# A change to a kernel

A Trainium2 kernel in Tile. Each change is traced through the code before it is run; then its result is given, and at the end why.

## The inputs

From the reference program:

~~~python
D_MODEL = 1024
BATCH = 1
SEQ = 1024
DEPTH = 2
MEM_LEN = 256
EPS = 1e-6
Q_BLOCK = 128
A_HEADS = 8
A_QK_DIM = 64
A_V_DIM = 2 * A_QK_DIM
A_WIDTH = A_HEADS * A_V_DIM
B_WIDTH = D_MODEL // 2
CONV_W = 3
C_HEADS = 12
C_DIM = 128
C_WIDTH = C_HEADS * C_DIM
X_HEADS = 4
X_DIM = 128
X_WIDTH = X_HEADS * X_DIM
EVEN_MIX = A_WIDTH + B_WIDTH + X_WIDTH
ODD_MIX = C_WIDTH + X_WIDTH
EVEN_IN = 4 * A_WIDTH + 4 * B_WIDTH + 2 * X_WIDTH
ODD_IN = 4 * C_WIDTH + C_HEADS + 2 * X_WIDTH
kernel_name = "hybrid_diffattn_shortconv_fox_memxattn"
_drawn_inputs = setup_inputs
def setup_inputs(seed: int = 0) -> dict:
    key = jax.random.key(seed)
    ks = jax.random.split(key, 32)
    it = iter(range(32))
    ne = (DEPTH + 1) // 2
    no = DEPTH // 2
    def nrm(shape, scale):
        return scale * jax.random.normal(ks[next(it)], shape, jnp.float32)
    def gain(shape):
        return 1.0 + 0.02 * jax.random.normal(ks[next(it)], shape, jnp.float32)
    return {
        "x": nrm((BATCH, SEQ, D_MODEL), 1.0),
        "mem": nrm((BATCH, MEM_LEN, D_MODEL), 1.0),
        "e_norm_g": gain((ne, D_MODEL)),
        "e_w_in": nrm((ne, D_MODEL, EVEN_IN), D_MODEL ** -0.5),
        "e_w_out": nrm((ne, EVEN_MIX, D_MODEL), EVEN_MIX ** -0.5),
        "e_a_q_norm_g": gain((ne, A_QK_DIM)),
        "e_a_k_norm_g": gain((ne, A_QK_DIM)),
        "e_a_lambda": nrm((ne, 4, A_QK_DIM), 0.1),
        "e_a_out_norm_g": gain((ne, A_V_DIM)),
        "e_b_conv_w": nrm((ne, CONV_W, B_WIDTH), CONV_W ** -0.5),
        "e_b_conv_b": nrm((ne, B_WIDTH), 0.02),
        "e_x_q_norm_g": gain((ne, X_DIM)),
        "e_x_k_norm_g": gain((ne, X_DIM)),
        "e_mem_norm_g": gain((ne, D_MODEL)),
        "e_w_mem_kv": nrm((ne, D_MODEL, 2 * X_WIDTH), D_MODEL ** -0.5),
        "o_norm_g": gain((no, D_MODEL)),
        "o_w_in": nrm((no, D_MODEL, ODD_IN), D_MODEL ** -0.5),
        "o_w_out": nrm((no, ODD_MIX, D_MODEL), ODD_MIX ** -0.5),
        "o_c_q_norm_g": gain((no, C_DIM)),
        "o_c_k_norm_g": gain((no, C_DIM)),
        "o_c_forget_b": 3.0 + nrm((no, C_HEADS), 0.5),
        "o_x_q_norm_g": gain((no, X_DIM)),
        "o_x_k_norm_g": gain((no, X_DIM)),
        "o_mem_norm_g": gain((no, D_MODEL)),
        "o_w_mem_kv": nrm((no, D_MODEL, 2 * X_WIDTH), D_MODEL ** -0.5),
    }
def setup_inputs(seed=0):
    import zlib
    import numpy as np
    out = dict(_drawn_inputs(seed))
    spreads = {}
    factors = {'e_norm_g': 3.353,
     'e_a_q_norm_g': 8.0,
     'e_a_k_norm_g': 8.0,
     'e_a_out_norm_g': 8.0,
     'e_b_conv_b': 8.0,
     'e_x_q_norm_g': 8.0,
     'e_x_k_norm_g': 8.0,
     'e_mem_norm_g': 8.0,
     'o_norm_g': 8.0,
     'o_c_q_norm_g': 8.0,
     'o_c_k_norm_g': 8.0,
     'o_x_q_norm_g': 8.0,
     'o_x_k_norm_g': 8.0,
     'o_mem_norm_g': 8.0}
    for name, (base, spread) in spreads.items():
        noise = np.random.default_rng([zlib.crc32(name.encode()), seed]).standard_normal(out[name].shape)
        drawn = base * np.exp(spread * noise) if base else spread * noise
        out[name] = __import__('jax').numpy.asarray(drawn.astype(out[name].dtype))
    for name, factor in factors.items():
        out[name] = (out[name] * factor).astype(out[name].dtype)
    return out
~~~

## The kernel

This version passes the check below.

~~~python
from contextlib import ExitStack, contextmanager
import concourse.bass as bass
import concourse.tile as tile
from concourse import mybir
from concourse.masks import make_identity
F32 = mybir.dt.float32
F32R = mybir.dt.float32r
AF = mybir.ActivationFunctionType
ALU = mybir.AluOpType
AX = mybir.AxisListType
PSUM = bass.MemoryType.PSUM
DRAM = bass.MemoryType.DRAM
P = 128
T = 1024
D = 1024
KC = D // P
NB = T // P
M = 256
EPS = 1e-6
NEG = -1.0e32
LAM_INIT = 0.2
DEFER = 2
QNB = 4
HP = 8000
AP = 4000
MENG = lambda nc: (nc.vector, nc.gpsimd)
def f32(ap):
    return ap.bitcast(F32)
class Trunk:
    def __init__(self, ctx, tc, io):
        self.tc, self.nc, self.io = tc, tc.nc, io
        nc = self.nc
        self.const = ctx.enter_context(tc.tile_pool(name="const", bufs=1))
        self.up = ctx.enter_context(tc.tile_pool(name="up", bufs=1))
        self.pa = ctx.enter_context(tc.tile_pool(name="pa", bufs=1))
        self.st = ctx.enter_context(tc.tile_pool(name="st", bufs=4))
        self.ps = ctx.enter_context(tc.tile_pool(name="ps", bufs=2, space=PSUM))
        self.dr = ctx.enter_context(tc.tile_pool(name="dr", bufs=1, space=DRAM))
        self.y_dr = [self.dr.tile([16 * P, T], F32, name=f"y_dr{i}") for i in range(2)]
        self.h_dr = self.dr.tile([T, D], F32, name="h_dr")
        self.xm = [self.dr.tile([4, P, 2, M], F32, name=f"xm{i}") for i in range(2)]
        self.on_dr = self.dr.tile([8, T], F32, name="on_dr")
        self.cum_dr = self.dr.tile([12, T], F32, name="cum_dr")
        self.ident = self.const.tile([P, P], F32, name="ident")
        make_identity(nc, self.ident)
        self.ones_r = self.const.tile([P, 2], F32R, name="ones_r")
        nc.vector.tensor_scalar(out=self.ones_r, in0=self.ident[:, :2], scalar1=0.0, scalar2=1.0, op0=ALU.mult, op1=ALU.add)
        self.neghalf = self.const.tile([P, 8], F32, name="neghalf")
        nc.vector.memset(self.neghalf, -0.5)
        self.queue, self.groups = [], 0
        self.attb, self.gorder = 3, (3, 2, 1, 0)
        self.wq_n, self.e1b, self.ptb = 384, 3, 2
    def params(self):
        nc, io = self.nc, self.io
        def col(name, src, n, reps=1):
            t = self.const.tile([P, 1], F32, name=name)
            for r in range(reps):
                nc.sync.dma_start(out=t[r * n:(r + 1) * n, :], in_=src.rearrange("a n -> n a"))
            return t
        def prod(name, a, b, s):
            t = self.const.tile([P, 1], F32, name=name)
            nc.vector.tensor_tensor(out=t, in0=a, in1=b, op=ALU.mult)
            nc.vector.tensor_scalar(out=t, in0=t, scalar1=s, scalar2=None, op0=ALU.mult)
            return t
        self.g_a = prod("g_a", col("aq", io["e_a_q_norm_g"], 64, 2), col("ak", io["e_a_k_norm_g"], 64, 2), 64.0 ** -0.5)
        self.g_c = prod("g_c", col("cq", io["o_c_q_norm_g"], P), col("ck", io["o_c_k_norm_g"], P), float(P) ** -0.5)
        self.g_x = [
            prod("g_x0", col("xq0", io["e_x_q_norm_g"], P), col("xk0", io["e_x_k_norm_g"], P), float(P) ** -0.5),
            prod("g_x1", col("xq1", io["o_x_q_norm_g"], P), col("xk1", io["o_x_k_norm_g"], P), float(P) ** -0.5),
        ]
        og = col("og", io["e_a_out_norm_g"], P)
        self.g_o = self.const.tile([P, 1], F32, name="g_o")
        nc.vector.tensor_scalar(out=self.g_o, in0=og, scalar1=0.5 * (1.0 - LAM_INIT), scalar2=None, op0=ALU.mult)
        self.lam = self.const.tile([P, 1], F32, name="lam")
        self.cw = self.const.tile([P, 4, 3], F32, name="cw")
        for k in range(3):
            nc.sync.dma_start(out=self.cw[:, :, k], in_=io["e_b_conv_w"][0, k].rearrange("(g p) -> p g", p=P))
        self.cb = self.const.tile([P, 4], F32, name="cb")
        nc.sync.dma_start(out=self.cb, in_=io["e_b_conv_b"][0].rearrange("(g p) -> p g", p=P))
        self.fb = self.const.tile([P, 12], F32, name="fb")
        nc.sync.dma_start(out=self.fb, in_=io["o_c_forget_b"].broadcast_to([P, 12]))
    def later(self, groups, fn):
        self.queue.append((self.groups + groups, fn))
    def tick(self):
        self.groups += 1
        while self.queue and self.queue[0][0] <= self.groups:
            self.queue.pop(0)[1]()
    def flush(self):
        while self.queue:
            self.queue.pop(0)[1]()
    def rstd(self, ms, n):
        nc = self.nc
        v = self.st.tile([P, 8], F32, name="rs_v")
        nc.gpsimd.tensor_scalar(out=v[:, :n], in0=ms, scalar1=EPS, scalar2=None, op0=ALU.add)
        r = self.st.tile([P, 8], F32, name="rs_r")
        nc.gpsimd.tensor_tensor(out=r[:, :n], in0=v[:, :n], in1=self.neghalf[:, :n], op=ALU.pow)
        return r[:, :n]
    def split(self, hi, lo, src, lo_eng):
        nc = self.nc
        nc.scalar.activation(out=hi, in_=src, func=AF.Copy)
        lo_eng.tensor_tensor(out=lo, in0=src, in1=f32(hi), op=ALU.subtract)
    def norm_block(self, src, gb, xn, dst_hi, dst_lo):
        nc = self.nc
        ms = self.st.tile([P, 8], F32, name="nb_ms")
        nc.scalar.activation(out=xn, in_=src, func=AF.Square, scale=1.0 / 32.0, accum_out=ms[:, 0:1])
        r = self.rstd(ms[:, 0:1], 1)
        nc.vector.scalar_tensor_tensor(out=xn, in0=src, scalar=r, in1=gb, op0=ALU.mult, op1=ALU.mult)
        for j in range(2):
            tp = self.ps.tile([P, 512], F32, name="pt", tag="t", bufs=3)
            for i in range(4):
                c = 4 * j + i
                nc.tensor.transpose(tp[:, i * P:(i + 1) * P], xn[:, c * P:(c + 1) * P], self.ident)
            tv = tp.rearrange("p (c t) -> p c t", c=4)
            o = 0
            while o < 4:
                (h, n), (l, _) = dst_hi.pop(0), dst_lo.pop(0)
                self.split(h, l, tv[:, o:o + n, :], nc.vector)
                o += n
    def new_u(self):
        self.u = [[self.up.tile([P, KC, 512], F32R, name=f"u{p}{h}", tag="u", bufs=4) for h in range(2)] for p in range(2)]
    def u_blk(self, part, tb):
        return self.u[part][tb // 4][:, :, (tb % 4) * P:(tb % 4 + 1) * P]
    def u_dst(self, tb):
        return [[(self.u_blk(p, tb)[:, 4 * j:4 * j + 4, :], 4) for j in range(2)] for p in range(2)]
    def token_unit(self, w, groups, lhs_hi, lhs_lo, nblk, post, lo_eng=None, together=False):
        nc = self.nc
        n = sum(c for _, c in groups)
        wh, wl = [], []
        per = 2 if 2 * n <= 512 else 1
        for k0 in range(0, KC, per):
            raw = self.pa.tile([P, 512], F32, name="raw", tag="raw", bufs=4)[:, :per * n].rearrange("p (a c) -> p a c", a=per)
            o = 0
            for c0, cn in groups:
                nc.sync.dma_start(out=raw[:, :, o:o + cn], in_=w[k0 * P:(k0 + per) * P, c0:c0 + cn].rearrange("(a p) c -> p a c", p=P))
                o += cn
            for i in range(per):
                hi = self.p1.tile([P, self.wq_n], F32R, name="wqh", tag="wqh", bufs=8)
                lo = self.p1.tile([P, self.wq_n], F32R, name="wql", tag="wql", bufs=8)
                self.split(hi[:, :n], lo[:, :n], raw[:, i, :], lo_eng[(k0 + i) % len(lo_eng)] if lo_eng else nc.gpsimd)
                wh.append(hi[:, :n])
                wl.append(lo[:, :n])
        step = nblk if together else 1
        for t0 in range(0, nblk, step):
            blks = [(tb, self.ps.tile([P, 512], F32, name="pd", tag="ds"[tb - t0], bufs=2), lhs_hi(tb), lhs_lo(tb)) for tb in range(t0, t0 + step)]
            for k in range(KC):
                h, l = wh[k], wl[k]
                for tb, ps, ah, al in blks:
                    nc.tensor.matmul(ps[:, :n], lhsT=ah(k), rhs=h, start=(k == 0), stop=False)
                    nc.tensor.matmul(ps[:, :n], lhsT=ah(k), rhs=l, start=False, stop=False)
                    nc.tensor.matmul(ps[:, :n], lhsT=al(k), rhs=h, start=False, stop=(k == KC - 1))
            for tb, ps, _, _ in blks:
                with self.tc.high_priority(HP):
                    post(tb, ps)
            self.tick()
    def u_lhs(self, part):
        def f(tb):
            blk = self.u_blk(part, tb)
            return lambda k: blk[:, k, :]
        return f
    def feature_unit(self, w, c0, post, halves=(0, 1)):
        nc = self.nc
        wh, wl = [], []
        for j in range(2):
            raw = self.pa.tile([P, 4, P], F32, name="rawf", tag="raw", bufs=4)
            nc.sync.dma_start(out=raw, in_=w[j * 512:(j + 1) * 512, c0:c0 + P].rearrange("(k p) c -> p k c", p=P))
            wh.append(self.pa.tile([P, 4, P], F32R, name="wfh", tag="wfh", bufs=3))
            wl.append(self.pa.tile([P, 4, P], F32R, name="wfl", tag="wfl", bufs=3))
            self.split(wh[j], wl[j], raw, nc.gpsimd)
        for half in halves:
            ps = self.ps.tile([P, 512], F32, name="pd", tag="d", bufs=2)
            uh, ul = self.u[0][half], self.u[1][half]
            for k in range(KC):
                h, l = wh[k // 4][:, k % 4, :], wl[k // 4][:, k % 4, :]
                nc.tensor.matmul(ps, lhsT=h, rhs=uh[:, k, :], start=(k == 0), stop=False)
                nc.tensor.matmul(ps, lhsT=l, rhs=uh[:, k, :], start=False, stop=False)
                nc.tensor.matmul(ps, lhsT=h, rhs=ul[:, k, :], start=False, stop=(k == KC - 1))
            with self.tc.high_priority(HP):
                post(half, ps)
            self.tick()
    def gate_unit(self, w, c0):
        nc = self.nc
        gate = self.p1.tile([P, T], F32, name="gate", tag="gate", bufs=1)
        def post(half, ps):
            self.gate_half(gate[:, half * 512:(half + 1) * 512], ps)
        self.feature_unit(w, c0, post)
        return gate
    def gate_half(self, out, ps):
        nc = self.nc
        th = self.pa.tile([P, 512], F32, name="th", tag="hs", bufs=3)
        nc.scalar.activation(out=th, in_=ps, func=AF.Tanh, scale=0.5)
        nc.vector.scalar_tensor_tensor(out=out, in0=th, scalar=1.0, in1=ps, op0=ALU.add, op1=ALU.mult)
    def evac(self, ps, n):
        raw = self.p1.tile([P, self.wq_n], F32, name="qr", tag="qr", bufs=QNB)
        self.nc.scalar.activation(out=raw[:, :n], in_=ps[:, :n], func=AF.Copy)
        return raw
    def qk_norm(self, x, ng, gs):
        nc = self.nc
        sq = self.p1.tile([P, 256], F32, name="sq", tag="sq", bufs=1)
        nc.scalar.activation(out=sq, in_=x[:, :256], func=AF.Square, scale=float(gs) ** -0.5)
        ms = self.st.tile([P, 8], F32, name="qk_ms")
        nc.vector.tensor_reduce(out=ms[:, :ng], in_=sq.rearrange("p (g c) -> p g c", g=ng), axis=AX.X, op=ALU.add)
        r = self.rstd(ms[:, :ng], ng)
        v = x[:, :256].rearrange("p (g c) -> p g c", g=ng)
        nc.vector.tensor_tensor(out=v, in0=v, in1=r.unsqueeze(2).broadcast_to([P, ng, gs]), op=ALU.mult)
        return x
    def qk_transpose(self, qns, dsts, col):
        nc = self.nc
        tp = self.ps.tile([P, 512], F32, name="pt", tag="t", bufs=3)
        for s in range(2):
            for i in range(2):
                nc.tensor.transpose(tp[:, s * 256 + i * P:s * 256 + (i + 1) * P], qns[i][:, s * P:(s + 1) * P], self.ident)
        for s, (hi, lo, g) in enumerate(dsts):
            src = tp[:, s * 256:(s + 1) * 256]
            h, l = (x[col // 512][:, col % 512:col % 512 + 256] for x in (hi, lo))
            if g is None:
                self.split(h, l, src, nc.vector)
            else:
                nc.scalar.activation(out=h, in_=src, func=AF.Copy, scale=g)
                nc.vector.scalar_tensor_tensor(out=l, in0=src, scalar=g, in1=f32(h), op0=ALU.mult, op1=ALU.subtract)
    def qk_transpose_pairs(self, qns, q, k, g, col):
        nc = self.nc
        tp = self.ps.tile([P, 512], F32, name="pt", tag="t", bufs=3)
        for s in range(2):
            for i in range(2):
                nc.tensor.transpose(tp[:, s * 256 + i * P:s * 256 + (i + 1) * P], qns[i][:, s * P:(s + 1) * P], self.ident)
        q1, q2, k1, k2, kl = (x[col // 512][:, col % 512:col % 512 + 256] for x in q + k)
        top, bot = slice(0, 64), slice(64, P)
        for qt, mine, other in ((q1, top, bot), (q2, bot, top)):
            src = tp[mine, 0:256]
            nc.scalar.activation(out=qt[mine, :], in_=src, func=AF.Copy, scale=g[mine, :])
            nc.vector.scalar_tensor_tensor(out=qt[other, :], in0=src, scalar=g[mine, :], in1=f32(qt[mine, :]), op0=ALU.mult, op1=ALU.subtract)
        for kt, mine, other in ((k1, top, bot), (k2, bot, top)):
            src = tp[mine, 256:512]
            nc.scalar.activation(out=kt[mine, :], in_=src, func=AF.Copy)
            nc.scalar.activation(out=kt[other, :], in_=src, func=AF.Copy)
            nc.vector.tensor_tensor(out=kl[mine, :], in0=src, in1=f32(kt[mine, :]), op=ALU.subtract)
    def att_half(self, name):
        return self.p1.tile([P, 512], F32R, name=name, tag=name, bufs=self.attb)
    def att_tiles(self, *names):
        r = [[None, None] for _ in names]
        for half in range(2):
            for i, n in enumerate(names):
                r[i][half] = self.att_half(n)
        return r
    def mem_kv(self, layer, mem, g, w):
        nc = self.nc
        gb = self.p1.tile([P, T + 4], F32, name="mgb", tag="c1", bufs=1)[:, :D]
        nc.sync.dma_start(out=gb, in_=g.broadcast_to([P, D]))
        um = [[self.p1.tile([P, 4, M], F32R, name="um", tag=t, bufs=n) for _ in range(2)] for t, n in (("E1", self.e1b), ("E2", 2))]
        for b in range(2):
            x = self.p1.tile([P, T], F32, name="mx", tag="E1", bufs=self.e1b)
            nc.sync.dma_start(out=x, in_=mem[b * P:(b + 1) * P, :])
            xn = self.p1.tile([P, T], F32, name="mxn", tag="bias", bufs=1)
            self.norm_block(x, gb, xn, *[[(t[:, :, b * P:(b + 1) * P], 4) for t in um[i]] for i in range(2)])
        def lhs(part):
            return lambda b: (lambda k: um[part][k // 4][:, k % 4, b * P:(b + 1) * P])
        for pr in range(2):
            qns = []
            def post_k(b, ps, pr=pr, qns=qns):
                qns.append(self.qk_norm(self.evac(ps, 256), 2, P))
                if b == 1:
                    tp = self.ps.tile([P, 512], F32, name="pt", tag="t", bufs=3)
                    for s in range(2):
                        for i in range(2):
                            nc.tensor.transpose(tp[:, s * 256 + i * P:s * 256 + (i + 1) * P], qns[i][:, s * P:(s + 1) * P], self.ident)
                    kt = self.pa.tile([P, 512], F32, name="mkt", tag="hs", bufs=3)
                    nc.scalar.activation(out=kt, in_=tp, func=AF.Copy)
                    for s in range(2):
                        nc.sync.dma_start(out=self.xm[layer][2 * pr + s, :, 0, :], in_=kt[:, s * 256:(s + 1) * 256])
            self.token_unit(w, [(pr * 256, 256)], lhs(0), lhs(1), 2, post_k, MENG(nc), True)
            def post_v(b, ps, pr=pr):
                vt = self.pa.tile([P, 512], F32, name="mvt", tag="hs", bufs=3)
                nc.scalar.activation(out=vt[:, :256], in_=ps[:, :256], func=AF.Copy)
                for s in range(2):
                    nc.sync.dma_start(out=self.xm[layer][2 * pr + s, :, 1, b * P:(b + 1) * P], in_=vt[:, s * P:(s + 1) * P])
            self.token_unit(w, [(512 + pr * 256, 256)], lhs(0), lhs(1), 2, post_v, MENG(nc), True)
    @staticmethod
    def chunks(kext):
        return [(0, kext)] if kext <= 512 else [(0, 512), (512, kext)]
    def scores(self, terms, qb, c0, c1):
        nc = self.nc
        ps = self.ps.tile([P, 512], F32, name="pss", tag="s", bufs=2)
        qs = slice(qb % 4 * P, (qb % 4 + 1) * P)
        n = c1 - c0
        for i, (q, k, rows) in enumerate(terms):
            nc.tensor.matmul(ps[:, :n], lhsT=q[qb // 4][rows, qs], rhs=k[c0 // 512][rows, c0 % 512:c0 % 512 + n],
                             start=(i == 0), stop=(i == len(terms) - 1))
        return ps[:, :n]
    @staticmethod
    def terms3(q, k):
        a = slice(0, P)
        return [(q[0], k[0], a), (q[0], k[1], a), (q[1], k[0], a)]
    def biased(self, terms, qb, bias, e, mx):
        nc = self.nc
        kext = (qb + 1) * P
        prev = -3.0e38
        ch = self.chunks(kext)
        for i, (c0, c1) in enumerate(ch):
            ps = self.scores(terms, qb, c0, c1)
            if i == len(ch) - 1:
                acc = mx
            else:
                acc = self.st.tile([P, 8], F32, name="mxp")[:, 0:1]
            nc.vector.tensor_tensor_reduce(out=e[:, c0:c1], in0=ps, in1=bias[:, c0:c1], scale=1.0, scalar=prev,
                                           op0=ALU.add, op1=ALU.max, accum_out=acc)
            prev = acc
    def pv(self, g, es, vh, vl, nkb, causal):
        nc = self.nc
        o = self.ps.tile([P, 512], F32, name="po", tag="o", bufs=1)
        for j in range(nkb // 2):
            pt = self.ps.tile([P, 512], F32, name="pt", tag="t", bufs=3)
            last = causal and 2 * j + 2 == nkb
            for kk in range(2):
                kb = 2 * j + kk
                for qi in range(2):
                    if last and kk == 1 and qi == 0:
                        continue
                    off = 256 if last and kk == 1 else kk * 256 + qi * P
                    nc.tensor.transpose(pt[:, off:off + P], es[qi][:, kb * P:(kb + 1) * P], self.ident)
            w = 384 if last else 512
            ph = self.p1.tile([P, 512], F32R, name="pth", tag="pth", bufs=self.ptb)
            pl = self.p1.tile([P, 512], F32R, name="ptl", tag="ptl", bufs=self.ptb)
            self.split(ph[:, :w], pl[:, :w], pt[:, :w], nc.vector)
            for kk in range(2):
                kb = 2 * j + kk
                if last and kk == 1:
                    src, dst = slice(256, 384), slice(128, 256)
                else:
                    src, dst = slice(kk * 256, (kk + 1) * 256), slice(0, 256)
                end = kb == nkb - 1
                nc.tensor.matmul(o[:, dst], lhsT=vh(kb), rhs=ph[:, src], start=(kb == 0), stop=False)
                nc.tensor.matmul(o[:, dst], lhsT=vl(kb), rhs=ph[:, src], start=False, stop=False)
                nc.tensor.matmul(o[:, dst], lhsT=vh(kb), rhs=pl[:, src], start=False, stop=end)
        return o[:, :256]
    def emit_y(self, layer, chunk, g, y):
        self.nc.sync.dma_start(out=self.y_dr[layer][chunk * P:(chunk + 1) * P, g * 256:(g + 1) * 256], in_=y)
    def gated_y(self, layer, chunk, g, o, gate):
        y = self.pa.tile([P, 256], F32, name="y", tag="y", bufs=2)
        self.nc.vector.scalar_tensor_tensor(out=y, in0=o, scalar=0.5, in1=gate[:, g * 256:(g + 1) * 256], op0=ALU.mult, op1=ALU.mult)
        self.emit_y(layer, chunk, g, y)
    def qkv_unit(self, w, cols, ng, gs, g, extra=None, pairs=False):
        nc = self.nc
        qh, ql, kh, kl, vh, vl = self.att_tiles("qh", "ql", "kh", "kl", "vh", "vl")
        kd = self.att_tiles("kd")[0] if pairs else None
        qns = []
        def post(tb, ps):
            raw = self.evac(ps, 384 if extra is None else 396)
            qns.append(self.qk_norm(raw, ng, gs))
            vs = slice(tb % 4 * P, (tb % 4 + 1) * P)
            self.split(vh[tb // 4][:, vs], vl[tb // 4][:, vs], raw[:, 256:384], nc.gpsimd)
            if extra is not None:
                extra[1](tb, raw)
            if tb % 2:
                if pairs:
                    self.later(DEFER, lambda: self.qk_transpose_pairs(qns[tb - 1:tb + 1], (qh, ql), (kh, kd, kl), g, (tb - 1) * P))
                else:
                    self.later(DEFER, lambda: self.qk_transpose(qns[tb - 1:tb + 1], [(qh, ql, g), (kh, kl, None)], (tb - 1) * P))
        groups = [(c, P) for c in cols]
        if extra is not None:
            groups.append(extra[0])
        self.token_unit(w, groups, self.u_lhs(0), self.u_lhs(1), NB, post)
        return (qh, ql), (kh, kd, kl) if pairs else (kh, kl), *[(lambda kb, v=v: v[kb // 4][:, kb % 4 * P:(kb % 4 + 1) * P]) for v in (vh, vl)]
    def lam_setup(self):
        nc, io = self.nc, self.io
        lp = self.pa.tile([P, 512], F32, name="lp", tag="hs", bufs=3)[:, :256].rearrange("p (b c) -> p b c", b=4)
        nc.sync.dma_start(out=lp, in_=io["e_a_lambda"].rearrange("a b c -> a (b c)").broadcast_to([P, 256]).rearrange("p (b c) -> p b c", b=4))
        lpm = self.pa.tile([P, 512], F32, name="lpm", tag="hs", bufs=3)[:, :128].rearrange("p (b c) -> p b c", b=2)
        nc.vector.tensor_tensor(out=lpm, in0=lp[:, 0::2, :], in1=lp[:, 1::2, :], op=ALU.mult)
        ls = self.st.tile([P, 8], F32, name="lsl")[:, :2]
        nc.vector.tensor_reduce(out=ls, in_=lpm, axis=AX.X, op=ALU.add)
        nc.scalar.activation(out=ls, in_=ls, func=AF.Exp)
        nc.vector.tensor_tensor(out=self.lam, in0=ls[:, 0:1], in1=ls[:, 1:2], op=ALU.subtract)
        nc.vector.tensor_scalar(out=self.lam, in0=self.lam, scalar1=LAM_INIT, scalar2=None, op0=ALU.add)
    def diff_head(self, h, w, between=None):
        qt, kt, vh, vl = self.qkv_unit(w, [h * P, 1024 + h * P, 2048 + h * P], 4, 64, self.g_a, pairs=True)
        top, bot, full = slice(0, 64), slice(64, P), slice(0, P)
        maps = ([(qt[0], kt[0], full), (qt[0], kt[2], top)], [(qt[1], kt[1], full), (qt[1], kt[2], bot)])
        gate = self.gate_unit(w, 3072 + h * P)
        self.flush()
        if between is not None:
            between()
        with self.tc.high_priority(AP):
            self.diff_attend(h, maps, vh, vl, gate)
    def diff_attend(self, h, maps, vh, vl, gate):
        nc = self.nc
        bias = self.bias
        nc.vector.tensor_scalar(out=bias, in0=bias, scalar1=0.5, scalar2=None, op0=ALU.mult)
        ms = self.st.tile([P, 8], F32, name="on_ms")
        for g in self.gorder:
            es = []
            for qb in (2 * g, 2 * g + 1):
                kext = (qb + 1) * P
                e1 = self.p1.tile([P, T], F32, name="e1", tag="E1", bufs=self.e1b)
                e2 = self.p1.tile([P, T], F32, name="e2", tag="E2", bufs=2)
                mx = self.st.tile([P, 8], F32, name="mx")
                win = bias[:, (NB - 1 - qb) * P:]
                self.biased(maps[0], qb, win, e1, mx[:, 0:1])
                self.biased(maps[1], qb, win, e2, mx[:, 1:2])
                nm = self.st.tile([P, 8], F32, name="nm")
                nc.vector.tensor_scalar(out=nm[:, :2], in0=mx[:, :2], scalar1=-1.0, scalar2=None, op0=ALU.mult)
                ls = self.st.tile([P, 8], F32, name="ls")
                for m, e in enumerate((e1, e2)):
                    nc.scalar.activation(out=e[:, :kext], in_=e[:, :kext], func=AF.Exp, bias=nm[:, m:m + 1], accum_out=ls[:, m:m + 1])
                rl = self.st.tile([P, 8], F32, name="rl")
                nc.vector.reciprocal(out=rl[:, :2], in_=ls[:, :2])
                nc.vector.tensor_tensor(out=rl[:, 2:3], in0=rl[:, 1:2], in1=self.lam, op=ALU.mult)
                nc.gpsimd.tensor_tensor(out=e2[:, :kext], in0=e2[:, :kext], in1=rl[:, 2:3].broadcast_to([P, kext]), op=ALU.mult)
                nc.vector.scalar_tensor_tensor(out=e1[:, :kext], in0=e1[:, :kext], scalar=rl[:, 0:1], in1=e2[:, :kext], op0=ALU.mult, op1=ALU.subtract)
                es.append(e1)
            o = self.pv(g, es, vh, vl, 2 * g + 2, True)
            gs = slice(g * 256, (g + 1) * 256)
            y = self.pa.tile([P, 256], F32, name="y", tag="y", bufs=2)
            nc.vector.scalar_tensor_tensor(out=y, in0=o, scalar=self.g_o, in1=gate[:, gs], op0=ALU.mult, op1=ALU.mult)
            self.emit_y(0, h, g, y)
            sq = self.pa.tile([P, 256], F32, name="osq", tag="y", bufs=2)
            nc.scalar.activation(out=sq, in_=o, func=AF.Square)
            sh = self.p1.tile([P, 512], F32R, name="sqh", tag="pth", bufs=self.ptb)[:, :256]
            sl = self.p1.tile([P, 512], F32R, name="sql", tag="ptl", bufs=self.ptb)[:, :256]
            self.split(sh, sl, sq, nc.gpsimd)
            sp = self.ps.tile([P, 512], F32, name="psm", tag="o", bufs=1)
            for i in range(2):
                nc.tensor.matmul(sp[:, 2 * i:2 * i + 2], lhsT=sh[:, i * P:(i + 1) * P], rhs=self.ones_r, start=True, stop=False)
                nc.tensor.matmul(sp[:, 2 * i:2 * i + 2], lhsT=sl[:, i * P:(i + 1) * P], rhs=self.ones_r, start=False, stop=True)
            nc.vector.tensor_scalar(out=ms[:, 2 * g:2 * g + 2], in0=sp[:, 0:4:2], scalar1=1.0 / P, scalar2=EPS, op0=ALU.mult, op1=ALU.add)
        rr = self.st.tile([P, 8], F32, name="onr")
        nc.gpsimd.tensor_tensor(out=rr, in0=ms, in1=self.neghalf, op=ALU.pow)
        nc.sync.dma_start(out=self.on_dr[h].rearrange("(b p) -> p b", p=P), in_=rr)
    def conv_group(self, g, w):
        nc = self.nc
        ch = self.p1.tile([P, T + 4], F32, name="ch", tag="c1", bufs=1)
        nc.vector.memset(ch[:, 0:2], 0.0)
        def post_h(half, ps):
            nc.scalar.activation(out=ch[:, 2 + half * 512:2 + (half + 1) * 512], in_=ps, func=AF.Copy)
        self.feature_unit(w, 4096 + g * P, post_h)
        def post_c(half, ps):
            s = ch[:, 2 + half * 512:2 + (half + 1) * 512]
            nc.vector.tensor_tensor(out=s, in0=s, in1=ps, op=ALU.mult)
        self.feature_unit(w, 4608 + g * P, post_c)
        yield
        def post_b(half, ps):
            o = half * 512
            c = self.pa.tile([P, 512], F32, name="cv", tag="hs", bufs=3)
            nc.vector.tensor_scalar(out=c, in0=ch[:, o + 2:o + 514], scalar1=self.cw[:, g, 2:3], scalar2=self.cb[:, g:g + 1], op0=ALU.mult, op1=ALU.add)
            nc.vector.scalar_tensor_tensor(out=c, in0=ch[:, o + 1:o + 513], scalar=self.cw[:, g, 1:2], in1=c, op0=ALU.mult, op1=ALU.add)
            nc.vector.scalar_tensor_tensor(out=c, in0=ch[:, o:o + 512], scalar=self.cw[:, g, 0:1], in1=c, op0=ALU.mult, op1=ALU.add)
            nc.vector.tensor_tensor(out=ch[:, o + 2:o + 514], in0=c, in1=ps, op=ALU.mult)
        self.feature_unit(w, 5120 + g * P, post_b, halves=(1, 0))
        def post_z(half, ps):
            z = self.pa.tile([P, 512], F32, name="zz", tag="hs", bufs=3)
            self.gate_half(z, ps)
            for i in range(2):
                y = self.pa.tile([P, 256], F32, name="y", tag="y", bufs=2)
                q = 2 * half + i
                nc.vector.scalar_tensor_tensor(out=y, in0=ch[:, 2 + q * 256:2 + (q + 1) * 256], scalar=0.5, in1=z[:, i * 256:(i + 1) * 256], op0=ALU.mult, op1=ALU.mult)
                self.emit_y(0, 8 + g, q, y)
        self.feature_unit(w, 5632 + g * P, post_z)
        yield
    def x_pair(self, layer, pr, w, cq, cz):
        nc = self.nc
        q0h, q0l, q1h, q1l = self.att_tiles("qh", "ql", "kh", "kl")
        qns = []
        g = self.g_x[layer]
        def post(tb, ps):
            qns.append(self.qk_norm(self.evac(ps, 256), 2, P))
            if tb % 2:
                self.later(DEFER, lambda: self.qk_transpose(qns[tb - 1:tb + 1], [(q0h, q0l, g), (q1h, q1l, g)], (tb - 1) * P))
        self.token_unit(w, [(cq + pr * 256, 256)], self.u_lhs(0), self.u_lhs(1), NB, post)
        for s, q in enumerate(((q0h, q0l), (q1h, q1l))):
            head = 2 * pr + s
            xh, xl = self.att_half("vh"), self.att_half("vl")
            xr = self.pa.tile([P, 512], F32, name="xr", tag="hs", bufs=3)
            nc.sync.dma_start(out=xr, in_=self.xm[layer][head].rearrange("p a m -> p (a m)"))
            self.split(xh, xl, xr, nc.gpsimd)
            gate = self.gate_unit(w, cz + head * P)
            self.flush()
            k = ([xh], [xl])
            vh, vl = [(lambda kb, v=v: v[:, M + kb * P:M + (kb + 1) * P]) for v in (xh, xl)]
            with self.tc.high_priority(AP):
                self.x_attend(layer, head, q, k, vh, vl, gate)
    def x_attend(self, layer, head, q, k, vh, vl, gate):
        nc = self.nc
        for g4 in range(4):
            es = []
            for qb in (2 * g4, 2 * g4 + 1):
                ps = self.scores(self.terms3(q, k), qb, 0, M)
                e = self.p1.tile([P, T], F32, name="ex", tag="E1", bufs=self.e1b)[:, :M]
                nm = self.st.tile([P, 8], F32, name="nm")
                nc.vector.tensor_reduce(out=nm[:, 0:1], in_=ps, axis=AX.X, op=ALU.max, negate=True)
                ls = self.st.tile([P, 8], F32, name="ls")
                nc.scalar.activation(out=e, in_=ps, func=AF.Exp, bias=nm[:, 0:1], accum_out=ls[:, 0:1])
                rl = self.st.tile([P, 8], F32, name="rl")
                nc.vector.reciprocal(out=rl[:, 0:1], in_=ls[:, 0:1])
                nc.vector.tensor_scalar(out=e, in0=e, scalar1=rl[:, 0:1], scalar2=None, op0=ALU.mult)
                es.append(e)
            o = self.pv(g4, es, vh, vl, 2, False)
            self.gated_y(layer, 12 + head, g4, o, gate)
    def forget_gates(self, fl):
        nc = self.nc
        def small(name):
            return self.p1.tile([P, NB, 12], F32, name=name)
        e, w, d, l = small("fg_e"), small("fg_w"), small("fg_d"), small("fg_l")
        nc.scalar.activation(out=e, in_=fl, func=AF.Abs)
        nc.scalar.activation(out=e, in_=e, func=AF.Exp, scale=-1.0)
        nc.vector.tensor_scalar(out=w, in0=e, scalar1=1.0, scalar2=None, op0=ALU.add)
        nc.vector.tensor_scalar(out=d, in0=w, scalar1=-1.0, scalar2=None, op0=ALU.add)
        nc.vector.tensor_tensor(out=d, in0=e, in1=d, op=ALU.subtract)
        nc.scalar.activation(out=l, in_=w, func=AF.Ln)
        nc.vector.reciprocal(out=w, in_=w)
        nc.vector.tensor_tensor(out=d, in0=d, in1=w, op=ALU.mult)
        nc.vector.tensor_tensor(out=l, in0=l, in1=d, op=ALU.add)
        nc.vector.scalar_tensor_tensor(out=l, in0=fl, scalar=0.0, in1=l, op0=ALU.min, op1=ALU.subtract)
        nc.vector.tensor_scalar(out=l, in0=l, scalar1=-1.0, scalar2=None, op0=ALU.mult)
        nl = self.p1.tile([P, T], F32, name="fg_nl", tag="E2", bufs=2)
        on = self.p1.tile([P, T], F32, name="fg_on", tag="E2", bufs=2)
        cm = self.p1.tile([P, T], F32, name="fg_cm", tag="E1", bufs=self.e1b)
        nc.vector.memset(on[:12, :T], 1.0)
        for j in range(2):
            tp = self.ps.tile([P, 512], F32, name="pt", tag="t", bufs=3)
            for i in range(4):
                nc.tensor.transpose(tp[:12, i * P:(i + 1) * P], l[:, 4 * j + i, :], self.ident)
            nc.vector.tensor_copy(out=nl[:12, j * 512:(j + 1) * 512], in_=tp[:12, :])
        nc.vector.tensor_tensor_scan(out=cm[:12, :T], data0=on[:12, :T], data1=nl[:12, :T], initial=0.0, op0=ALU.mult, op1=ALU.add)
        nc.sync.dma_start(out=self.cum_dr, in_=cm[:12, :T])
        tp = self.ps.tile([P, 512], F32, name="pt", tag="t", bufs=3)
        for tb in range(NB):
            nc.tensor.transpose(tp[:, tb * 12:(tb + 1) * 12], cm[:12, tb * P:(tb + 1) * P], self.ident[:12, :12])
        nc.vector.tensor_copy(out=self.cqn, in_=tp[:, :96].rearrange("p (b h) -> p b h", b=NB))
    def fox_head(self, h, w):
        nc = self.nc
        extra = None
        if h == 0:
            fl = self.p1.tile([P, NB, 12], F32, name="fl")
            def post_f(tb, ps):
                nc.vector.tensor_tensor(out=fl[:, tb, :], in0=ps[:, 384:396], in1=self.fb, op=ALU.add)
            extra = ((6144, 12), post_f)
        q, k, vh, vl = self.qkv_unit(w, [h * P, 1536 + h * P, 3072 + h * P], 2, P, self.g_c, extra)
        if h == 0:
            self.forget_gates(fl)
        gate = self.gate_unit(w, 4608 + h * P)
        self.flush()
        ck = self.p1.tile([P, T], F32, name="ck", tag="bias", bufs=1)
        nc.sync.dma_start(out=ck, in_=self.cum_dr[h:h + 1, :].broadcast_to([P, T]))
        with self.tc.high_priority(AP):
            self.fox_attend(h, q, k, vh, vl, ck, gate)
    def fox_attend(self, h, q, k, vh, vl, ck, gate):
        nc = self.nc
        for g in self.gorder:
            es = []
            for qb in (2 * g, 2 * g + 1):
                kext = (qb + 1) * P
                b = self.p1.tile([P, T], F32, name="fbias", tag="E2", bufs=2)
                nc.gpsimd.tensor_tensor(out=b[:, :kext], in0=ck[:, :kext], in1=self.cqn[:, qb, h:h + 1].broadcast_to([P, kext]), op=ALU.subtract)
                nc.gpsimd.affine_select(out=b[:, kext - P:kext], in_=b[:, kext - P:kext], pattern=[[-1, P]], compare_op=ALU.is_ge,
                                        fill=NEG, base=0, channel_multiplier=1)
                e = self.p1.tile([P, T], F32, name="e1", tag="E1", bufs=self.e1b)
                mx = self.st.tile([P, 8], F32, name="mx")
                self.biased(self.terms3(q, k), qb, b, e, mx[:, 0:1])
                nm = self.st.tile([P, 8], F32, name="nm")
                nc.vector.tensor_scalar(out=nm[:, :1], in0=mx[:, :1], scalar1=-1.0, scalar2=None, op0=ALU.mult)
                ls = self.st.tile([P, 8], F32, name="ls")
                nc.scalar.activation(out=e[:, :kext], in_=e[:, :kext], func=AF.Exp, bias=nm[:, 0:1], accum_out=ls[:, 0:1])
                rl = self.st.tile([P, 8], F32, name="rl")
                nc.vector.reciprocal(out=rl[:, 0:1], in_=ls[:, 0:1])
                nc.vector.tensor_scalar(out=e[:, :kext], in0=e[:, :kext], scalar1=rl[:, 0:1], scalar2=None, op0=ALU.mult)
                es.append(e)
            o = self.pv(g, es, vh, vl, 2 * g + 2, True)
            self.gated_y(1, h, g, o, gate)
    def out_weights(self, w, half, tiles, chunks):
        nc = self.nc
        for c in chunks:
            raw = self.pa.tile([P, 512], F32, name="wraw", tag="raw", bufs=4)
            nc.sync.dma_start(out=raw, in_=w[c * P:(c + 1) * P, half * 512:(half + 1) * 512])
            self.split(tiles(0, c), tiles(1, c), raw, nc.vector if c % 2 else nc.gpsimd)
    def out_block(self, layer, tb, half, tiles, res, dst):
        nc = self.nc
        ts = slice(tb * P, (tb + 1) * P)
        ps = self.ps.tile([P, 512], F32, name="pd", tag="d", bufs=2)
        rs = self.pa.tile([P, 512], F32, name="rs", tag="hs", bufs=3)
        nc.sync.dma_start(out=rs, in_=res[ts, half * 512:(half + 1) * 512])
        for j in range(4):
            yr = self.pa.tile([P, 4, P], F32, name="yr2", tag="raw", bufs=4)
            nc.sync.dma_start(out=yr, in_=self.y_dr[layer][j * 512:(j + 1) * 512, ts].rearrange("(c p) t -> p c t", p=P))
            if layer == 0 and j < 2:
                rn = self.pa.tile([P, 4, P], F32, name="rn", tag="raw", bufs=4)
                nc.sync.dma_start(out=rn, in_=self.on_dr[4 * j:4 * j + 4, ts].unsqueeze(0).broadcast_to([P, 4, P]))
                nc.vector.tensor_tensor(out=yr, in0=yr, in1=rn, op=ALU.mult)
            yh = self.pa.tile([P, 4, P], F32R, name="yh2", tag="wfh", bufs=3)
            yl = self.pa.tile([P, 4, P], F32R, name="yl2", tag="wfl", bufs=3)
            self.split(yh, yl, yr, nc.vector)
            for i in range(4):
                c = 4 * j + i
                h, l = tiles(0, c), tiles(1, c)
                nc.tensor.matmul(ps, lhsT=yh[:, i, :], rhs=h, start=(c == 0), stop=False)
                nc.tensor.matmul(ps, lhsT=yh[:, i, :], rhs=l, start=False, stop=False)
                nc.tensor.matmul(ps, lhsT=yl[:, i, :], rhs=h, start=False, stop=(c == 15))
        nc.vector.tensor_tensor(out=dst, in0=ps, in1=rs, op=ALU.add)
    def out_proj(self, layer, w, res, dst, g_next):
        nc, tc = self.nc, self.tc
        with tc.tile_pool(name=f"p2_{layer}", bufs=1, reuse_waits="tile") as p2:
            self.new_u()
            u = self.u
            w0 = lambda part, c: u[part][c // 8][:, c % 8, :]
            ws = [[p2.tile([P, 512], F32R, name=f"wo{p}_{c}") for c in range(16)] for p in range(2)]
            w1 = lambda part, c: ws[part][c]
            self.out_weights(w, 0, w0, range(16))
            for tb in range(NB):
                ob = self.pa.tile([P, 512], F32, name="ob", tag="hs", bufs=3)
                self.out_block(layer, tb, 0, w0, res, ob)
                nc.sync.dma_start(out=dst[tb * P:(tb + 1) * P, :512], in_=ob)
                self.out_weights(w, 1, w1, range(2 * tb, 2 * tb + 2))
            if g_next is not None:
                gb = p2.tile([P, D], F32, name="gb2")
                nc.sync.dma_start(out=gb, in_=g_next.broadcast_to([P, D]))
                self.new_u()
            for tb in range(NB):
                ts = slice(tb * P, (tb + 1) * P)
                hb = p2.tile([P, D], F32, name="hb", bufs=2)
                self.out_block(layer, tb, 1, w1, res, hb[:, 512:])
                nc.sync.dma_start(out=dst[ts, 512:], in_=hb[:, 512:])
                if g_next is not None:
                    nc.sync.dma_start(out=hb[:, :512], in_=dst[ts, :512])
                    xn = p2.tile([P, D], F32, name="xn2", bufs=2)
                    self.norm_block(hb, gb, xn, *self.u_dst(tb))
    def run(self, out):
        nc, tc, io = self.nc, self.tc, self.io
        mem = io["mem"][0]
        with tc.tile_pool(name="p1_0", bufs=1) as self.p1:
            gb = self.p1.tile([P, T], F32, name="gb", tag="bias", bufs=1)
            nc.sync.dma_start(out=gb, in_=io["e_norm_g"].broadcast_to([P, D]))
            self.new_u()
            for tb in range(NB):
                x = self.p1.tile([P, T], F32, name="x", tag="E1", bufs=self.e1b)
                nc.sync.dma_start(out=x[:, :D], in_=io["x"][0, tb * P:(tb + 1) * P, :])
                xn = self.p1.tile([P, T], F32, name="xn", tag="E2", bufs=2)
                self.norm_block(x[:, :D], gb, xn[:, :D], *self.u_dst(tb))
            self.params()
            self.lam_setup()
            w = io["e_w_in"][0]
            def first():
                self.mem_kv(0, mem, io["e_mem_norm_g"], io["e_w_mem_kv"][0])
                self.mem_kv(1, mem, io["o_mem_norm_g"], io["o_w_mem_kv"][0])
                self.bias = self.p1.tile([P, T], F32, name="abias", tag="bias", bufs=1)
                nc.gpsimd.iota(self.bias, pattern=[[1, T]], base=-(NB - 1) * P, channel_multiplier=-1, allow_small_or_imprecise_dtypes=True)
                nc.gpsimd.affine_select(out=self.bias, in_=self.bias, pattern=[[-1, T]], compare_op=ALU.is_ge, fill=NEG,
                                        base=(NB - 1) * P, channel_multiplier=1)
            for h in range(8):
                self.diff_head(h, w, first if h == 0 else None)
                if h % 2 == 0:
                    conv = self.conv_group(h // 2, w)
                next(conv)
            for pr in range(2):
                self.x_pair(0, pr, w, 6144, 6656)
        self.out_proj(0, io["e_w_out"][0], io["x"][0], self.h_dr, io["o_norm_g"])
        with tc.tile_pool(name="p1_1", bufs=1, reuse_waits="tile") as self.p1:
            self.wq_n, self.e1b, self.ptb = 396, 3, 3
            w = io["o_w_in"][0]
            self.cqn = self.p1.tile([P, NB, 12], F32, name="cqn")
            for h in range(12):
                self.fox_head(h, w)
            for pr in range(2):
                self.x_pair(1, pr, w, 6156, 6668)
        self.out_proj(1, io["o_w_out"][0], self.h_dr, out, None)
_INS = ['x', 'mem', 'e_norm_g', 'e_w_in', 'e_w_out', 'e_a_q_norm_g', 'e_a_k_norm_g', 'e_a_lambda',
        'e_a_out_norm_g', 'e_b_conv_w', 'e_b_conv_b', 'e_x_q_norm_g', 'e_x_k_norm_g', 'e_mem_norm_g',
        'e_w_mem_kv', 'o_norm_g', 'o_w_in', 'o_w_out', 'o_c_q_norm_g', 'o_c_k_norm_g', 'o_c_forget_b',
        'o_x_q_norm_g', 'o_x_k_norm_g', 'o_mem_norm_g', 'o_w_mem_kv']
def build(tc, io, out):
    with ExitStack() as ctx:
        Trunk(ctx, tc, io).run(out)
def kernel(**inputs):
    import numpy as _np
    import concourse.bacc as _bacc
    import concourse.tile as _tile
    from concourse import mybir as _mybir
    from concourse.bass_utils import run_bass_kernel_spmd as _run
    nc = _bacc.Bacc("TRN2", target_bir_lowering=False, num_devices=1)
    arrays, io = {}, {}
    for name in _INS:
        a = _np.ascontiguousarray(inputs[name])
        arrays[f"in_{name}_dram"] = a
        io[name] = nc.dram_tensor(f"in_{name}_dram", a.shape, _mybir.dt.from_np(a.dtype), kind="ExternalInput").ap()
    out = nc.dram_tensor("out_0_dram", (1, T, D), F32, kind="ExternalOutput").ap()
    with _tile.TileContext(nc, schedule_with_timeline_sim=True) as tc:
        build(tc, io, out[0])
    r = _run(nc, [arrays], core_ids=[0])
    return r.results[0]["out_0_dram"]
~~~

## The check

Each version is built for the chip and then run in the instruction-level simulator with its race detector on. The run must end, and the outputs must be finite and agree with the reference within bounds. A version can fail by a data race, a semaphore race, a deadlock, NaN or inf, wrong values, a read of memory that it has not written, or a refusal by the build. The simulator fills memory that was never written with NaN and refuses most reads of bytes that still belong to an earlier tile. Tile gives a tile its slot at its first write; tiles of one tag take their slots in the order in which the code first writes them, while other ready work may be reordered; a deadlock over slots is found when the kernel is built.

## Change 1, to the kernel above

~~~diff
--- before.py
+++ after.py
@@ -102,7 +102,14 @@
     def norm_block(self, src, gb, xn, dst_hi, dst_lo):
         nc = self.nc
         ms = self.st.tile([P, 8], F32, name="nb_ms")
-        nc.scalar.activation(out=xn, in_=src, func=AF.Square, scale=1.0 / 32.0, accum_out=ms[:, 0:1])
+        if xn is None:
+            for j in range(2):
+                junk = self.pa.tile([P, 512], F32, name="junk", tag="hs", bufs=3)
+                nc.scalar.activation(out=junk, in_=src[:, j * 512:(j + 1) * 512], func=AF.Square, scale=1.0 / 32.0, accum_out=ms[:, j + 1:j + 2])
+            nc.vector.tensor_tensor(out=ms[:, 0:1], in0=ms[:, 1:2], in1=ms[:, 2:3], op=ALU.add)
+            xn = src
+        else:
+            nc.scalar.activation(out=xn, in_=src, func=AF.Square, scale=1.0 / 32.0, accum_out=ms[:, 0:1])
         r = self.rstd(ms[:, 0:1], 1)
         nc.vector.scalar_tensor_tensor(out=xn, in0=src, scalar=r, in1=gb, op0=ALU.mult, op1=ALU.mult)
         for j in range(2):
@@ -122,7 +129,7 @@
         return self.u[part][tb // 4][:, :, (tb % 4) * P:(tb % 4 + 1) * P]
     def u_dst(self, tb):
         return [[(self.u_blk(p, tb)[:, 4 * j:4 * j + 4, :], 4) for j in range(2)] for p in range(2)]
-    def token_unit(self, w, groups, lhs_hi, lhs_lo, nblk, post, lo_eng=None, together=False):
+    def token_unit(self, w, groups, lhs_hi, lhs_lo, nblk, post, lo_eng=None, together=False, mid=None):
         nc = self.nc
         n = sum(c for _, c in groups)
         wh, wl = [], []
@@ -141,6 +148,8 @@
                 wl.append(lo[:, :n])
         step = nblk if together else 1
         for t0 in range(0, nblk, step):
+            if mid is not None and t0 == nblk // 2:
+                mid()
             blks = [(tb, self.ps.tile([P, 512], F32, name="pd", tag="ds"[tb - t0], bufs=2), lhs_hi(tb), lhs_lo(tb)) for tb in range(t0, t0 + step)]
             for k in range(KC):
                 h, l = wh[k], wl[k]
@@ -244,14 +253,13 @@
         return r
     def mem_kv(self, layer, mem, g, w):
         nc = self.nc
-        gb = self.p1.tile([P, T + 4], F32, name="mgb", tag="c1", bufs=1)[:, :D]
+        gb = self.p1.tile([P, T], F32, name="mgb", tag="bias", bufs=1)
         nc.sync.dma_start(out=gb, in_=g.broadcast_to([P, D]))
         um = [[self.p1.tile([P, 4, M], F32R, name="um", tag=t, bufs=n) for _ in range(2)] for t, n in (("E1", self.e1b), ("E2", 2))]
         for b in range(2):
             x = self.p1.tile([P, T], F32, name="mx", tag="E1", bufs=self.e1b)
             nc.sync.dma_start(out=x, in_=mem[b * P:(b + 1) * P, :])
-            xn = self.p1.tile([P, T], F32, name="mxn", tag="bias", bufs=1)
-            self.norm_block(x, gb, xn, *[[(t[:, :, b * P:(b + 1) * P], 4) for t in um[i]] for i in range(2)])
+            self.norm_block(x, gb, None, *[[(t[:, :, b * P:(b + 1) * P], 4) for t in um[i]] for i in range(2)])
         def lhs(part):
             return lambda b: (lambda k: um[part][k // 4][:, k % 4, b * P:(b + 1) * P])
         for pr in range(2):
@@ -338,7 +346,7 @@
         y = self.pa.tile([P, 256], F32, name="y", tag="y", bufs=2)
         self.nc.vector.scalar_tensor_tensor(out=y, in0=o, scalar=0.5, in1=gate[:, g * 256:(g + 1) * 256], op0=ALU.mult, op1=ALU.mult)
         self.emit_y(layer, chunk, g, y)
-    def qkv_unit(self, w, cols, ng, gs, g, extra=None, pairs=False):
+    def qkv_unit(self, w, cols, ng, gs, g, extra=None, pairs=False, mid=None):
         nc = self.nc
         qh, ql, kh, kl, vh, vl = self.att_tiles("qh", "ql", "kh", "kl", "vh", "vl")
         kd = self.att_tiles("kd")[0] if pairs else None
@@ -358,7 +366,7 @@
         groups = [(c, P) for c in cols]
         if extra is not None:
             groups.append(extra[0])
-        self.token_unit(w, groups, self.u_lhs(0), self.u_lhs(1), NB, post)
+        self.token_unit(w, groups, self.u_lhs(0), self.u_lhs(1), NB, post, mid=mid)
         return (qh, ql), (kh, kd, kl) if pairs else (kh, kl), *[(lambda kb, v=v: v[kb // 4][:, kb % 4 * P:(kb % 4 + 1) * P]) for v in (vh, vl)]
     def lam_setup(self):
         nc, io = self.nc, self.io
@@ -371,8 +379,8 @@
         nc.scalar.activation(out=ls, in_=ls, func=AF.Exp)
         nc.vector.tensor_tensor(out=self.lam, in0=ls[:, 0:1], in1=ls[:, 1:2], op=ALU.subtract)
         nc.vector.tensor_scalar(out=self.lam, in0=self.lam, scalar1=LAM_INIT, scalar2=None, op0=ALU.add)
-    def diff_head(self, h, w, between=None):
-        qt, kt, vh, vl = self.qkv_unit(w, [h * P, 1024 + h * P, 2048 + h * P], 4, 64, self.g_a, pairs=True)
+    def diff_head(self, h, w, mid=None, between=None):
+        qt, kt, vh, vl = self.qkv_unit(w, [h * P, 1024 + h * P, 2048 + h * P], 4, 64, self.g_a, pairs=True, mid=mid)
         top, bot, full = slice(0, 64), slice(64, P), slice(0, P)
         maps = ([(qt[0], kt[0], full), (qt[0], kt[2], top)], [(qt[1], kt[1], full), (qt[1], kt[2], bot)])
         gate = self.gate_unit(w, 3072 + h * P)
@@ -643,11 +651,12 @@
                 nc.gpsimd.iota(self.bias, pattern=[[1, T]], base=-(NB - 1) * P, channel_multiplier=-1, allow_small_or_imprecise_dtypes=True)
                 nc.gpsimd.affine_select(out=self.bias, in_=self.bias, pattern=[[-1, T]], compare_op=ALU.is_ge, fill=NEG,
                                         base=(NB - 1) * P, channel_multiplier=1)
+            conv = []
             for h in range(8):
-                self.diff_head(h, w, first if h == 0 else None)
                 if h % 2 == 0:
-                    conv = self.conv_group(h // 2, w)
-                next(conv)
+                    conv.append(self.conv_group(h // 2, w))
+                step = (lambda: next(conv[-1]))
+                self.diff_head(h, w, step, first if h == 0 else None)
             for pr in range(2):
                 self.x_pair(0, pr, w, 6144, 6656)
         self.out_proj(0, io["e_w_out"][0], io["x"][0], self.h_dr, io["o_norm_g"])
~~~

### Trace

1. The diff, in order.
   - `norm_block`: `xn is None` adds two `junk` tiles (pool `pa`, tag `hs`, bufs 3), accumulations into `ms[:, 1:2]` and `ms[:, 2:3]`, a VectorE add into `ms[:, 0:1]`, and `xn = src`.
   - `token_unit`: a `mid` argument, called when `t0 == nblk // 2`, before the `pd` tiles of that trip.
   - `mem_kv`: `mgb` moves from tag `c1` to tag `bias` (bufs 1), `mxn` disappears, and `None` is passed as `xn`.
   - `qkv_unit`: forwards `mid`.
   - `diff_head`: new signature `(h, w, mid=None, between=None)`.
   - `run`: conv generators go into a list, and each step runs inside the head's token unit instead of after its attention.

2. New statistics. For j=0 the Square reads columns 0:512 and accumulates into `ms` column 1; for j=1 it reads 512:1024 into column 2. Scale 1/32 squared gives 1/1024 per element, so the sum of the halves is the mean over 1024. Is column 0 written before `rstd` reads it? The VectorE add writes it after both ScalarE writes, through tracked accesses of one tile, and GpSimd reads only column 0. Both junk tiles are fully written and never read. All operands are SBUF fp32, legal on their engines. Columns 3 to 7 are read by nothing.

3. In-place normalisation. `scalar_tensor_tensor(out=xn, in0=src, ...)` now has out equal to in0. Could it consume overwritten data? The two patterns have identical start and steps, so each element is read before its own result is stored. The overlap hazard the Trainium skill describes in VectorE Perf Modes concerns shifted overlap in 2-port modes; here the shift is zero, and this op has a second tensor input, `gb`. Both Squares read `src` beforehand, and the tracked write-after-read orders them. Transposes then read the normalised `x`. Nothing needs the raw memory block afterwards.

4. Tag `bias`, one slot. Writers in code order in `p1_0`: `gb` of the initial norm, `mgb` of layer 0, `mgb` of layer 1, `abias`. The first is last read at tb=7 of the initial loop. `mgb` 0 is last read at b=1 of its `mem_kv`. `mgb` 1 is last read before the iota writes `abias`. With `mxn` left in this tag, `mgb` and `mxn` would both be live in one slot, but its allocation has been removed. At most one is live at a time. The tile is [128, 1024], which matches the DMA and both norm reads.

5. Tag `c1`, one slot. `ch` of group 0 is first written by the memset in head 0's mid call and last read in `post_z` during head 1's mid call. Between them lies `first()`, with both `mem_kv` calls. Does anything there write `c1`? `mgb` was its only other user and is now in `bias`. Groups 1, 2 and 3 begin in heads 2, 4, 6 and end in heads 3, 5, 7, so lifetimes do not meet.

6. Tags `E1` (3 slots) and `E2` (2). In `mem_kv`, x of b=0 comes first, then two `um` hi tiles on `E1`; x of b=1 is written after the last transpose of the first x. Live count is 3 of 3. The two `um` lo tiles fill `E2`. `junk` takes neither. Holding x through the transposes costs nothing extra, because x of b=1 comes later in code. The layer 1 call starts after the last layer 0 `um` read in its token units.

7. The mid trip. For a head, nblk=8 and step=1, so the call happens once, at t0=4. With group count G at entry: post(1) schedules its transpose pair for G+3, run after tb=2. post(3) schedules for G+5, and the tick after tb=3 gives G+4. The first feature half in mid ticks to G+5 and runs the pair for `qns[2:4]`, col 256, half 0. Is `tb` the right value in that delayed lambda? It belongs to that invocation of `post`, so it stays 3. `qr` holds at most raws 2 and 3 at mid and frees them before tb=4. At tb=6, raws 4, 5, 6 are live; after its tick 4 and 5 are consumed; tb=7 fits in four slots. The last pair runs in the gate unit or `flush`, before attention.

8. Slots inside mid. Eight `wqh` and eight `wql` tiles remain live across it. Feature units take `wfh`/`wfl` (two of three each), `raw`, and PSUM tag `d`. The token unit's `pd` for tb=3 has been read by its post, and the one for tb=4 is not yet created, so `d` has both banks. No accumulation group is left open: tb=3 ended with `stop` at k=7. The delayed transpose uses tag `t`. In `post_z`, `zz` and `th` occupy two of three `hs` slots, and `y` tiles end in their store.

9. Could the new order close a slot cycle with high-priority attention? Attention of head h-1 comes earlier in code than head h's token unit. Its `y` tiles are therefore earlier in their tag than the conv step's, which takes no tile in `E1`, `E2` or `pth`. The code order itself always has a free slot: `qh` and its siblings need two of three, `gate` is written after the preceding attention, and `ch` needs only its own earlier group. Each slot wait points to earlier code, so no cycle forms. Head 1's half 1 waits on attention 0, which needs nothing from head 1's conv step.

10. The generators. `step` evaluates `conv[-1]` when called, within the same iteration. h=0 appends group 0 and runs h/c; h=1 runs b/z; h=2 appends group 1; h=7 finishes group 3. That is eight steps, each generator having two yields, so `StopIteration` does not arise. Every `y_dr[0]` chunk 8 to 11 is still stored once, and `self.u` remains the initial u throughout. `diff_head(h, w, step, first...)` matches the positional order. `mem_kv`, the x pairs and the fox heads pass no `mid`.

11. The conv edge. Could `post_b` see unfinished `ch`? Its halves run (1, 0) in head 1, reading columns written by `post_h` and `post_c` in head 0, with columns 0:2 from the memset. Half 1 reads from column 512 before half 0 overwrites 2:514, as the (1, 0) order requires. The change leaves that sequence intact.

12. Space. No tag is added and none grows: `hs` already holds 512 fp32, `bias` 1024, and `c1` keeps T+4 from `ch`.

13. Weighing. The riskiest new access is `ch` living across `first()` in the single `c1` slot, closed by `mgb` using `tag="bias"` together with the removal of `mxn`. The in-place norm is next and closes on identical patterns. No fault was found in values, slots or order; the forecast is a pass, with a small remainder for the scheduler meeting the new interleaving.

Verdict before the run: it passes the check (chance of passing: 91 in 100).

### Result

The version passed the check.

## Why change 1 passed

A near version deadlocked:

~~~text
DeadlockException: Deadlock detected!
Tile mgb_982 (needed by I-983, InstDMACopy from kernel.py::250) is waiting for a slot of tag 'c1' of pool 'p1_0' (bufs=1); all of that tag's slots are held by ch_586.
Tile wqh_1159 (needed by I-1161, InstActivation from kernel.py::100) is waiting for a slot of tag 'wqh' (without tag= or offset=, a tile's tag is its name) of pool 'p1_0' (bufs=8); all of that tag's slots are held by wqh_1038, wqh_1042, wqh_1048, wqh_1052, wqh_1058, wqh_1062, wqh_1068, wqh_1072.
[cut]
~~~

From that version to this one:

~~~diff
--- before.py
+++ after.py
@@ -103,5 +103,12 @@
         nc = self.nc
         ms = self.st.tile([P, 8], F32, name="nb_ms")
-        nc.scalar.activation(out=xn, in_=src, func=AF.Square, scale=1.0 / 32.0, accum_out=ms[:, 0:1])
+        if xn is None:
+            for j in range(2):
+                junk = self.pa.tile([P, 512], F32, name="junk", tag="hs", bufs=3)
+                nc.scalar.activation(out=junk, in_=src[:, j * 512:(j + 1) * 512], func=AF.Square, scale=1.0 / 32.0, accum_out=ms[:, j + 1:j + 2])
+            nc.vector.tensor_tensor(out=ms[:, 0:1], in0=ms[:, 1:2], in1=ms[:, 2:3], op=ALU.add)
+            xn = src
+        else:
+            nc.scalar.activation(out=xn, in_=src, func=AF.Square, scale=1.0 / 32.0, accum_out=ms[:, 0:1])
         r = self.rstd(ms[:, 0:1], 1)
         nc.vector.scalar_tensor_tensor(out=xn, in0=src, scalar=r, in1=gb, op0=ALU.mult, op1=ALU.mult)
@@ -247,5 +254,5 @@
     def mem_kv(self, layer, mem, g, w):
         nc = self.nc
-        gb = self.p1.tile([P, T + 4], F32, name="mgb", tag="c1", bufs=1)[:, :D]
+        gb = self.p1.tile([P, T], F32, name="mgb", tag="bias", bufs=1)
         nc.sync.dma_start(out=gb, in_=g.broadcast_to([P, D]))
         um = [[self.p1.tile([P, 4, M], F32R, name="um", tag=t, bufs=n) for _ in range(2)] for t, n in (("E1", self.e1b), ("E2", 2))]
@@ -253,6 +260,5 @@
             x = self.p1.tile([P, T], F32, name="mx", tag="E1", bufs=self.e1b)
             nc.sync.dma_start(out=x, in_=mem[b * P:(b + 1) * P, :])
-            xn = self.p1.tile([P, T], F32, name="mxn", tag="bias", bufs=1)
-            self.norm_block(x, gb, xn, *[[(t[:, :, b * P:(b + 1) * P], 4) for t in um[i]] for i in range(2)])
+            self.norm_block(x, gb, None, *[[(t[:, :, b * P:(b + 1) * P], 4) for t in um[i]] for i in range(2)])
         def lhs(part):
             return lambda b: (lambda k: um[part][k // 4][:, k % 4, b * P:(b + 1) * P])
~~~

The weakest place is group 0's `ch`. Change 1 first writes it in head 0's `mid` call, and `post_z` last reads it in head 1's, so it holds the only `c1` slot across `first()` and both `mem_kv` calls. `mgb` now uses `tag="bias", bufs=1`. That slot is free there: the initial `gb` is finished and `abias` is written only after both `mem_kv` calls. Removing `mxn` keeps the slot to one tenant. The `None` branch puts the squares in `junk` and normalises `x` in place with identical patterns.

The near version kept `mgb` on `c1`, and its message says that slot is "held by ch_586". `ch` is released only by group 0's second conv step, in head 1's `mid` call. That step comes after four token blocks of head 1, whose weights queue in `wqh` behind those of `mem_kv`. The eight `wqh` tiles listed are likely the first `mem_kv` unit's: their ids rise by 4 and 6 alternately, which fits `per = 2` at n = 256. Their matmuls need `um`, which needs `mgb`, so the circle closes. The rest of the message is cut.

The rule comes from the message and the check's text: a tile's first write waits until a slot of its tag is free, and same-tag tiles follow code order.

On a chip. No chip run of this version is shown, and a pass in the simulator leaves that open.

The trace in hindsight. The forecast was right. Step 5 decided it, with step 4: `ch` spans `first()`, and `mgb` has left `c1` for a `bias` slot that is free by then. Recounted: the delayed transposes fall due at G+3 and G+5, and after four `mid` ticks at G+11 and G+13; `qr` peaks at three of four; eight `next` calls meet eight yields. Step 9's claim that no slot cycle forms was argued from code order, partly a guess about the scheduler. The result settles that doubt for the build, and step 3's in-place write for the simulator only.

To carry over. When work that fills a one-slot tag is moved earlier so that its tile lives across another call, list every tile of that tag first written in the span. If one moves to another one-slot tag, check that tag's tenants over the same span as well.
